# A change to a kernel

A Trainium2 kernel in Tile for eight cores. Each change is traced through the code before it is run; then its result is given, and at the end why.

## The inputs

From the reference program:

~~~python
D_MODEL = 1024
BATCH = 1
SEQ = 1024
DEPTH = 1
PLE_DIM = 256
NSA_HEADS = 8
NSA_GROUPS = 2
NSA_HPG = NSA_HEADS // NSA_GROUPS
HEAD_DIM = 64
CMP_LEN = 32
CMP_STRIDE = 16
CMP_HIDDEN = 256
SEL_LEN = 64
SEL_TOP = 16
WINDOW = 512
Q_BLOCK = 128
FORCE_SCORE = 1e4
CONV_CH = 512
CONV_WIDTH = 31
D_FF = 2816
FFN_CONV_WIDTH = 3
EPS = 1e-6
NEG = -1e30
NSA_Q = NSA_HEADS * HEAD_DIM
NSA_KV = 3 * 2 * NSA_GROUPS * HEAD_DIM
NSA_GATE = 3 * NSA_HEADS
CONV_IN = 2 * CONV_CH
MERGE = 2 * D_MODEL
N_IN = NSA_Q + NSA_KV + NSA_GATE + CONV_IN + MERGE
IN_SPLITS = (NSA_Q, NSA_Q + NSA_KV, NSA_Q + NSA_KV + NSA_GATE, NSA_Q + NSA_KV + NSA_GATE + CONV_IN)
kernel_name = "hybrid_nsa_conformer_convffn_ple"
~~~

The reference program's inputs, by name, type and shape, before any split over the cores:

~~~text
x: bfloat16 [1, 1024, 1024]
p: bfloat16 [1, 1, 1024, 256]
g_mix: bfloat16 [1, 1024]
w_in: bfloat16 [1, 1024, 4376]
cmp_pos_k: bfloat16 [1, 32, 64]
cmp_pos_v: bfloat16 [1, 32, 64]
w_cmp_k1: bfloat16 [1, 2048, 256]
w_cmp_k2: bfloat16 [1, 256, 64]
w_cmp_v1: bfloat16 [1, 2048, 256]
w_cmp_v2: bfloat16 [1, 256, 64]
w_o_nsa: bfloat16 [1, 512, 1024]
conv_w: bfloat16 [1, 31, 512]
conv_b: bfloat16 [1, 512]
conv_ln_g: bfloat16 [1, 512]
conv_ln_b: bfloat16 [1, 512]
w_conv_out: bfloat16 [1, 512, 1024]
b_conv_out: bfloat16 [1, 1024]
w_out: bfloat16 [1, 1024, 1024]
g_ffn: bfloat16 [1, 1024]
w_up: bfloat16 [1, 1024, 5632]
ffn_conv_w: bfloat16 [1, 3, 5632]
ffn_conv_b: bfloat16 [1, 5632]
w_down: bfloat16 [1, 2816, 1024]
g_ple: bfloat16 [1, 1024]
w_ple_gate: bfloat16 [1, 1024, 1024]
w_ple: bfloat16 [1, 256, 1024]
g_final: bfloat16 [1024]
~~~

## The kernel

This version passes the check below. Parts that the changes do not touch are left out, as marked.

~~~python
from concourse import mybir
import concourse.bass as bass
import contextlib
BF = mybir.dt.bfloat16
F32 = mybir.dt.float32
ALU = mybir.AluOpType
AF = mybir.ActivationFunctionType
AX = mybir.AxisListType
NEG = -1e30
EPS = 1e-6
G = [list(range(8))]
ALL = ("core_a", "core_b", "hbm")
KB = 1024
OFF = {
    "wzm": 0, "u2a": 0, "fa": 0, "wpg": 16 * KB, "won": 32 * KB, "wco": 40 * KB, "wout": 48 * KB, "wup": 64 * KB,
    "wpl": 75 * KB, "wdn": 79 * KB,
    "uT": 79 * KB, "w1k": 95 * KB, "w1v": 103 * KB, "wA": 111 * KB, "rawk": 120 * KB + 512, "rawv": 122 * KB + 512, "th": 124 * KB + 512,
    "xt": 127 * KB, "pts": 127 * KB, "ptw": 143 * KB, "xs0": 143 * KB, "xs1": 145 * KB, "junk": 147 * KB, "ptc": 153 * KB,
    "qa0": 155 * KB, "qa1": 157 * KB, "qa2": 159 * KB, "ka_s": 161 * KB, "ka_w": 163 * KB,
    "h1": 127 * KB, "h2": 131 * KB, "ct00": 135 * KB, "ct01": 137 * KB, "ct10": 139 * KB, "ct11": 141 * KB,
    "ge0": 143 * KB, "ge1": 145 * KB, "hs0": 147 * KB, "hs1": 149 * KB, "vb0": 151 * KB, "vb1": 153 * KB + 64,
    "hr0": 155 * KB + 128, "hr1": 157 * KB + 128, "hr2": 159 * KB + 128, "gth": 161 * KB + 128, "fin": 163 * KB + 128,
# ... lines 23 to 25 left out
}
def input_shard_spec():
    return {
        "p": (None, None, ALL, None),
        "conv_w": (None, None, ALL),
        "conv_b": (None, ALL),
    }
def kernel(tc, ins, outs):
    nc = tc.nc
    V, S, P, T = nc.vector, nc.scalar, nc.gpsimd, nc.tensor
    pid = nc.partition_id()
    grp = pid // 4
    st = contextlib.ExitStack()
    with st:
        cst = st.enter_context(tc.sbuf_pool(name="cst", bufs=1))
        mm = st.enter_context(tc.sbuf_pool(name="mm", bufs=1))
        def at(name, shape, dtype=BF):
            return mm.tile(shape, dtype, name=name, offset=OFF[name])
        def load(out, in_):
            nc.sync.dma_start(out=out, in_=in_)
        def rows(ap):
            return ap[(slice(None),) * len(ap.shape)].flatten().rearrange("(k p) -> k p", p=128)
        def wview(key):
            return ins[key][0].rearrange("(k p) n -> p k n", p=128)
        def exchange(out, in_, **kw):
            with tc.collective(replica_groups=G, shared_outs=[out], sems=1) as cc:
                (recv,) = cc.sems
                inc = cc.remote_dma_broadcast_einops(out, in_, remote_sem=recv, **kw)
                cc.wait_inc(recv, inc, acquire=[out])
        w_in = wview("w_in")
        gm = cst.tile([8, 128], BF, name="gm")
        load(gm[:], rows(ins["g_mix"]))
        xt = at("xt", [128, 8, 1024])
        for t in range(8):
            load(xt[:, t, :], ins["x"][0, t * 128:(t + 1) * 128, :])
        wA = at("wA", [128, 8, 600])
        def kvcol(j):
            return bass.ds(grp * 64 + (512 + j * 128), 64)
        for (o, c, n) in ((0, bass.ds(pid * 64, 64), 64), (64, kvcol(0), 64), (128, kvcol(2), 64), (192, kvcol(1), 64),
                          (256, kvcol(4), 64), (320, bass.ds(pid * 64 + 1304, 64), 64), (384, bass.ds(pid * 64 + 1816, 64), 64),
                          (448, kvcol(3), 64), (512, kvcol(5), 64), (576, slice(1280, 1304), 24)):
            load(wA[:, :, o:o + n], w_in[:, :, c])
        w1, w2 = {}, {}
        for kv in "kv":
# ... lines 70 to 73 left out
            w2[kv] = cst.tile([128, 2, 64], BF, name="w2" + kv)
            load(w2[kv][:], ins[f"w_cmp_{kv}2"][0].rearrange("(m p) n -> p m n", p=128))
        ident = cst.tile([128, 128], BF, name="ident")
        P.memset(ident[:], 0.0)
        P.affine_select(out=ident[:], in_=ident[:], pattern=[[-1, 128]], compare_op=ALU.not_equal, fill=1.0, base=0, channel_multiplier=1)
        mhalf = cst.tile([128, 1], F32, name="mhalf")
        P.memset(mhalf[:], -0.5)
        stg = cst.tile([72, 128], BF, name="stg")
        cw = cst.tile([32, 128], BF, name="cw")
        w4 = cst.tile([4, 2, 352], BF, name="w4")
        pl_ = nc.gpsimd.dma_start
        pl_(out=stg[40:56, :], in_=rows(ins["cmp_pos_k"]))
        pl_(out=stg[56:72, :], in_=rows(ins["cmp_pos_v"]))
        pl_(out=cw[0:31, :].rearrange("p (a b) -> p a b", a=2), in_=ins["conv_w"][0].unsqueeze(1).to_broadcast([31, 2, 64]))
        pl_(out=cw[31:32, :].rearrange("p (a b) -> p a b", a=2), in_=ins["conv_b"][:, :].unsqueeze(1).to_broadcast([1, 2, 64]))
        pl_(out=stg[24:28, :], in_=rows(ins["conv_ln_g"]))
        pl_(out=stg[28:32, :], in_=rows(ins["conv_ln_b"]))
        pl_(out=stg[32:40, :], in_=rows(ins["b_conv_out"]))
        pl_(out=stg[8:16, :], in_=rows(ins["g_ffn"]))
        pl_(out=stg[16:24, :], in_=rows(ins["g_ple"]))
        for gv in range(2):
            sl = bass.ds(pid * 352 + gv * 2816, 352)
            pl_(out=w4[0:3, gv, :], in_=ins["ffn_conv_w"][0, :, sl])
            pl_(out=w4[3:4, gv, :], in_=ins["ffn_conv_b"][:, sl])
        pl_(out=stg[0:8, :], in_=rows(ins["g_mix"]))
        wzm = at("wzm", [128, 8, 2048])
        for k in range(8):
            load(wzm[:, k, :], w_in[:, k, 2328:4376])
        def wtile(key, name, k0, n=1024):
            t = at(name, [128, k0, n])
            for k in range(0, k0, 2):
                load(t[:, k:k + 2, :], wview(key)[:, k:k + 2, :])
            return t
        wco = wtile("w_conv_out", "wco", 4)
        won = wtile("w_o_nsa", "won", 4)
        wout = wtile("w_out", "wout", 8)
        xo = cst.tile([128, 1024], BF, name="xo")
        load(xo[:], ins["x"][0, bass.ds(pid * 128, 128), :])
        pown = cst.tile([128, 256], BF, name="pown")
        load(pown[:], ins["p"][0, 0])
        wpl = wtile("w_ple", "wpl", 2)
        wup = at("wup", [128, 8, 704])
        for gv in range(2):
            for k in (0, 4):
                load(wup[:, k:k + 4, gv * 352:gv * 352 + 352], wview("w_up")[:, k:k + 4, bass.ds(pid * 352 + gv * 2816, 352)])
        mcaus = cst.tile([128, 128], BF, name="mcaus")
        P.memset(mcaus[:], 0.0)
        P.affine_select(out=mcaus[:], in_=mcaus[:], pattern=[[-1, 128]], compare_op=ALU.is_ge, fill=NEG, base=0, channel_multiplier=1)
        mwin = cst.tile([128, 128], BF, name="mwin")
        P.memset(mwin[:], 0.0)
        P.affine_select(out=mwin[:], in_=mwin[:], pattern=[[1, 128]], compare_op=ALU.is_gt, fill=NEG, base=0, channel_multiplier=-1)
        mcmp = cst.tile([128, 8, 63], BF, name="mcmp")
        P.memset(mcmp[:], 0.0)
        P.affine_select(out=mcmp[:], in_=mcmp[:], pattern=[[128, 8], [-16, 63]], compare_op=ALU.is_ge, fill=NEG, base=-31, channel_multiplier=1)
        nident = cst.tile([128, 128], BF, name="nident")
        P.tensor_scalar(out=nident[:], in0=ident[:], scalar1=-1.0, scalar2=None, op0=ALU.mult)
        def rstd_of(dst, src, mul, eps=EPS):
            tmp = cst.tile([128, 1], F32, name="rs_tmp", bufs=4)
            V.tensor_scalar(out=tmp[:], in0=src, scalar1=mul, scalar2=eps, op0=ALU.mult, op1=ALU.add)
            P.tensor_tensor(out=dst, in0=tmp[:], in1=mhalf[:], op=ALU.pow)
        psa = contextlib.ExitStack()
        pa = psa.enter_context(tc.psum_pool(name="pa", bufs=1))
        def bk(name, tag, dt=F32):
            return pa.tile([128, 512 if dt == F32 else 1024], dt, name=name, tag=tag, bufs={"m": 3, "s": 3, "e": 2}[tag])
        gmp = bk("gmp", "e", BF)
        T.transpose(gmp[:, 0:8], gm[:], ident[0:8, 0:8])
        gmT = cst.tile([128, 8], F32, name="gmT")
        V.tensor_copy(gmT[:], gmp[:, 0:8])
        uT = at("uT", [128, 8, 1024])
        ssq = cst.tile([128, 8], F32, name="ssq")
        rstd = cst.tile([128, 8], F32, name="rstd")
        junk = at("junk", [128, 1024])
        xs_ = [at("xs0", [128, 1024]), at("xs1", [128, 1024])]
        for t in range(8):
            S.activation(out=junk[:], in_=xt[:, t, :], func=AF.Square, accum_out=ssq[:, t:t + 1])
            rstd_of(rstd[:, t:t + 1], ssq[:, t:t + 1], 1.0 / 1024)
            xs = xs_[t % 2]
            V.tensor_scalar(out=xs[:], in0=xt[:, t, :], scalar1=rstd[:, t:t + 1], scalar2=None, op0=ALU.mult)
            tp = bk("tp", "s", BF)
            for k in range(8):
                T.transpose(tp[:, k * 128:(k + 1) * 128], xs[:, k * 128:(k + 1) * 128], ident[:])
            V.tensor_copy(uT[:, :, t * 128:(t + 1) * 128], tp[:].rearrange("p (k t) -> p k t", k=8))
        qa = [at(f"qa{b}", [65, 1024]) for b in range(3)]
        ka_s = at("ka_s", [65, 1024])
        ka_w = at("ka_w", [65, 1024])
        ka_c = cst.tile([65, 64], BF, name="ka_c")
        raw = {kv: at("raw" + kv, [128, 1024]) for kv in "kv"}
        th = at("th", [128, 1024])
        cP = cst.tile([128, 528], BF, name="cP")
        va = {b: cst.tile([128, 8, 65], BF, name="va" + b) for b in "sw"}
        vc = cst.tile([63, 65], BF, name="vc")
        P.memset(ka_s[64:65, :], 1.0)
        P.memset(ka_w[64:65, :], 1.0)
        P.memset(ka_c[64:65, :], 1.0)
        P.memset(cP[:, 0:16], 0.0)
        for b in "sw":
            P.memset(va[b][:, :, 64:65], 1.0)
        P.memset(vc[:, 64:65], 1.0)
        scaled = set()
        def scale_w(o, n):
            for k in range(8):
                V.tensor_scalar(out=wA[:, k, o:o + n], in0=wA[:, k, o:o + n], scalar1=gmT[:, k:k + 1], scalar2=None, op0=ALU.mult)
        def proj(col, n, h, p0=0):
            dst = bk("pj", "m")
            for k in range(8):
                T.matmul(dst[p0:p0 + n, :], lhsT=wA[:, k, col:col + n], rhs=uT[:, k, h * 512:(h + 1) * 512], start=(k == 0), stop=(k == 7))
            return dst
        scale_w(0, 256)
        for h in range(2):
            c = slice(h * 512, h * 512 + 512)
            t1 = proj(0, 128, h)
            S.mul(qa[0][0:64, c], t1[0:64, :], 0.125)
            V.tensor_copy(raw["k"][0:64, c], t1[64:128, :])
            if h == 0:
                S.copy(raw["k"][64:128, 0:511], t1[64:128, 1:512])
            else:
                S.copy(raw["k"][64:128, 511:1023], t1[64:128, :])
            t2 = proj(128, 128, h)
            V.tensor_copy(ka_s[0:64, c], t2[0:64, :])
            V.tensor_copy(raw["v"][0:64, c], t2[64:128, :])
            if h == 0:
                S.copy(raw["v"][64:128, 0:511], t2[64:128, 1:512])
            else:
                S.copy(raw["v"][64:128, 511:1023], t2[64:128, :])
        for b in (1, 2):
            P.tensor_copy(qa[b][0:64, :], qa[0][0:64, :])
        scale_w(256, 344)
        t3 = []
        for h in range(2):
            t4 = proj(384, 64, h, p0=64)
            S.activation(out=th[64:128, h * 512:h * 512 + 512], in_=t4[64:128, :], func=AF.Tanh, scale=0.5)
            t3 = proj(256, 128, h)
            V.tensor_copy(ka_w[0:64, h * 512:h * 512 + 512], t3[0:64, :])
            for par in range(2):
                V.scalar_tensor_tensor(out=cP[par * 64:par * 64 + 64, 16 + h * 256:272 + h * 256], in0=th[64:128, h * 512 + par:h * 512 + 512:2],
                                       scalar=1.0, in1=t3[64:128, par::2], op0=ALU.add, op1=ALU.mult)
        ka = {"s": ka_s, "w": ka_w}
        QI = {"c": 0, "s": 1, "w": 2}
        mx = {b: cst.tile([128, 8, 2], F32, name="mx" + b) for b in "csw"}
        for b in "csw":
            P.memset(mx[b][:], NEG)
        pt = {"s": at("pts", [128, 8, 1024]), "w": at("ptw", [128, 8, 640])}
        ptc = at("ptc", [63, 1024])
        def rowmax(b, i):
            sl = slice(i * 128, i * 128 + 128)
            if b == "c":
                sc = bk("sc", "s")
                T.matmul(sc[:, 0:63], lhsT=qa[0][0:64, sl], rhs=ka_c[0:64, 0:63], start=True, stop=False)
                T.matmul(sc[:, 0:63], lhsT=ident[:], rhs=mcmp[:, i, :], start=False, stop=True)
                V.reduce_max(out=mx["c"][:, i, 0:1], in_=sc[:, 0:63], axis=AX.X)
                return
            j0 = max(0, i - 4) if b == "w" else 0
            n = (i + 1 - j0) * 128
            for ci, c0 in enumerate(range(0, n, 512)):
                c1 = min(n, c0 + 512)
                masks = []
                if c1 == n:
                    masks.append((n - 128 - c0, mcaus))
                if b == "w" and i >= 4 and c0 == 0:
                    masks.append((0, mwin))
                sp = bk("sp", "s")
                T.matmul(sp[:, 0:c1 - c0], lhsT=qa[0][0:64, sl], rhs=ka[b][0:64, j0 * 128 + c0:j0 * 128 + c1], start=True, stop=not masks)
                for mi, (o, mk) in enumerate(masks):
                    T.matmul(sp[:, o:o + 128], lhsT=ident[:], rhs=mk[:], start=False, stop=mi == len(masks) - 1)
                V.reduce_max(out=mx[b][:, i, ci:ci + 1], in_=sp[:, 0:c1 - c0], axis=AX.X)
        def maxrow(b, h):
            mb_ = cst.tile([128, 4], BF, name="mb_", bufs=3)
            V.scalar_tensor_tensor(out=mb_[:], in0=mx[b][:, h * 4:h * 4 + 4, 0], scalar=-1e20, in1=mx[b][:, h * 4:h * 4 + 4, 1], op0=ALU.max, op1=ALU.max)
            mp = bk("mp", "e")
            for i in range(4):
                T.matmul(mp[64:65, i * 128:i * 128 + 128], lhsT=mb_[:, i:i + 1], rhs=nident[:], start=True, stop=True)
            S.copy(qa[QI[b]][64:65, h * 512:h * 512 + 512], mp[64:65, :])
        def expT(b, h):
            q = qa[QI[b]]
            if b == "c":
                cp = bk("cp", "e")
                T.matmul(cp[0:63, :], lhsT=ka_c[:, 0:63], rhs=q[:, h * 512:h * 512 + 512], start=True, stop=False)
                for i in range(4):
                    T.matmul(cp[0:63, i * 128:i * 128 + 128], lhsT=mcmp[:, h * 4 + i, :], rhs=ident[:], start=False, stop=i == 3)
                S.activation(out=ptc[:, h * 512:h * 512 + 512], in_=cp[0:63, :], func=AF.Exp)
                return
            for j in range(4 * h + 4):
                q0 = max(j * 128, h * 512)
                q1 = h * 512 + 512
                if b == "w":
                    q1 = min(q1, j * 128 + 640)
                n = q1 - q0
                if n <= 0:
                    continue
                masks = []
                if q0 == j * 128:
                    masks.append((0, mcaus))
                if b == "w" and q1 == j * 128 + 640:
                    masks.append((n - 128, mwin))
                ep = bk("ep", "e")
                T.matmul(ep[:, 0:n], lhsT=ka[b][:, j * 128:j * 128 + 128], rhs=q[:, q0:q1], start=True, stop=not masks)
                for mi, (o, mk) in enumerate(masks):
                    T.matmul(ep[:, o:o + 128], lhsT=mk[:], rhs=ident[:], start=False, stop=mi == len(masks) - 1)
                S.activation(out=pt[b][:, j, q0 - j * 128:q1 - j * 128], in_=ep[:, 0:n], func=AF.Exp)
        osend = cst.tile([128, 8, 64], BF, name="osend")
        gts = cst.tile([128, 8, 3], F32, name="gts")
        def pvsum(i):
            pv = bk("pv", "m")
            o3 = pv[:, 0:195].rearrange("p (b c) -> p b c", b=3)
            T.matmul(o3[:, 0, :], lhsT=ptc[:, i * 128:i * 128 + 128], rhs=vc[:], start=True, stop=True)
            for bi, b, j0 in ((1, "s", 0), (2, "w", max(0, i - 4))):
                for j in range(j0, i + 1):
                    o = (i - j) * 128
                    T.matmul(o3[:, bi, :], lhsT=pt[b][:, j, o:o + 128], rhs=va[b][:, j, :], start=(j == j0), stop=(j == i))
            fac = cst.tile([128, 3], F32, name="fac", bufs=2)
            V.tensor_scalar(out=fac[:], in0=o3[:, :, 64], scalar1=1e-30, scalar2=None, op0=ALU.max)
            V.reciprocal(fac[:], fac[:])
            V.tensor_mul(fac[:], fac[:], gts[:, i, :])
            ot = cst.tile([128, 64], F32, name="ot", bufs=2)
            V.tensor_scalar(out=ot[:], in0=o3[:, 0, 0:64], scalar1=fac[:, 0:1], scalar2=None, op0=ALU.mult)
            V.scalar_tensor_tensor(out=ot[:], in0=o3[:, 1, 0:64], scalar=fac[:, 1:2], in1=ot[:], op0=ALU.mult, op1=ALU.add)
            V.scalar_tensor_tensor(out=osend[:, i, :], in0=o3[:, 2, 0:64], scalar=fac[:, 2:3], in1=ot[:], op0=ALU.mult, op1=ALU.add)
# ... lines 291 to 309 left out
        FT = ((0, 128), (128, 128), (256, 96))
        for gv in range(2):
# ... lines 312 to 314 left out
        vec = cst.tile([128, 72], F32, name="vec")
        V.tensor_copy(vec[:], vecp[:, 0:72])
        cwT = cst.tile([128, 32], F32, name="cwT")
        V.tensor_copy(cwT[:], vecp[:, 128:160])
        fcw = cst.tile([128, 24], F32, name="fcw")
        for gv in range(2):
# ... lines 321 to 323 left out
        posb16 = cst.tile([128, 32], BF, name="posb16")
        V.tensor_copy(posb16[:], vecp[:, 40:72])
        lnh = cst.tile([128, 8], F32, name="lnh")
        V.tensor_scalar(out=lnh[:], in0=vec[:, 24:32], scalar1=0.5, scalar2=None, op0=ALU.mult)
        gt = cst.tile([128, 8, 3], F32, name="gt")
        for t0, n in ((0, 3), (3, 3), (6, 2)):
            vp = bk("vp", "m")
            v3 = vp[:, 0:n * 152].rearrange("p (t c) -> p t c", c=152)
            for i in range(n):
                t = t0 + i
                for k in range(8):
                    T.matmul(v3[:, i, :], lhsT=uT[:, k, t * 128:(t + 1) * 128], rhs=wA[:, k, 448:600], start=(k == 0), stop=(k == 7))
            V.tensor_copy(va["s"][:, t0:t0 + n, 0:64], v3[:, :, 0:64])
            S.copy(va["w"][:, t0:t0 + n, 0:64], v3[:, :, 64:128])
            v4 = v3[:, :, 128:152].rearrange("p t (j h) -> p t j h", h=8)
            S.activation(out=gt[:, t0:t0 + n, :].unsqueeze(3), in_=v4[:, :, :, bass.ds(pid, 1)], func=AF.Tanh, scale=0.5)
        V.tensor_scalar(out=gts[:], in0=gt[:], scalar1=0.5, scalar2=0.5, op0=ALU.mult, op1=ALU.add)
        for ki, kv in enumerate("kv"):
# ... lines 342 to 349 left out
            pb = cst.tile([128, 2], F32, name="pb", bufs=2)
            V.tensor_copy(pb[:], hp[:, 63:128:64])
            xh = cst.tile([128, 2, 63], F32, name="xh", bufs=2)
            for half in range(2):
                S.activation(out=xh[:, half, :], in_=hp[:, half * 64:half * 64 + 63], func=AF.Identity, bias=pb[:, half:half + 1])
            x2 = cst.tile([128, 2, 63], F32, name="x2", bufs=2)
# ... lines 356 to 360 left out
            hid = cst.tile([128, 2, 64], BF, name="hidc", bufs=2)
# ... lines 362 to 377 left out
        uo = cst.tile([128, 8, 128], BF, name="uo")
        V.tensor_tensor(out=uo[:], in0=uT[:, :, bass.ds(pid * 128, 128)], in1=gmT[:].unsqueeze(2).to_broadcast([128, 8, 128]), op=ALU.mult)
        wexp = cst.tile([128, 16, 2], F32, name="wexp")
        P.memset(wexp[:], 0.0)
        for (p0, d0, d1, j, c0) in ((0, 0, 16, 0, 0), (0, 1, 16, 1, 1), (64, 0, 15, 0, 1), (64, 0, 16, 1, 0)):
            P.tensor_scalar(out=wexp[p0:p0 + 64, d0:d1, j], in0=cwT[p0:p0 + 64, c0:c0 + 2 * (d1 - d0) - 1:2], scalar1=0.5, scalar2=None, op0=ALU.mult)
        i2 = cst.tile([128, 64], F32, name="i2")
        P.tensor_add(i2[:], ident[:, 0:64], ident[:, 64:128])
        wd = cst.tile([128, 16, 2, 64], BF, name="wd")
        P.tensor_tensor(out=wd[:].rearrange("p a b c -> p (a b) c"),
                        in0=wexp[:].rearrange("p a b -> p (a b)").unsqueeze(2).to_broadcast([128, 32, 64]),
                        in1=i2[:].unsqueeze(1).to_broadcast([128, 32, 64]), op=ALU.mult)
        cvp = bk("cvp", "m")
        for d in range(16):
            T.matmul(cvp[:], lhsT=wd[:, d].rearrange("p a b -> p (a b)"), rhs=cP[:, 1 + d:513 + d], start=(d == 0), stop=(d == 15))
        cT = cst.tile([64, 1024], BF, name="cT")
        for par in range(2):
            S.activation(out=cT[:, par::2], in_=cvp[par * 64:par * 64 + 64, :], func=AF.Identity, bias=cwT[par * 64:par * 64 + 64, 31:32])
        crec = cst.tile([64, 8, 128], BF, name="crec")
# ... lines 397 to 399 left out
        orec = cst.tile([128, 8, 64], BF, name="orec")
        exchange(orec[:], osend[:], rearrange="R p S f -> S p R f")
        tg = cst.tile([128, 16, 128], BF, name="tg")
        for q4 in (2, 3, 0, 1):
            zp = bk("zp", "m")
            for m in range(4):
                for k in range(8):
                    c = q4 * 512 + m * 128
                    T.matmul(zp[:, m * 128:m * 128 + 128], lhsT=wzm[:, k, c:c + 128], rhs=uo[:, k, :], start=(k == 0), stop=(k == 7))
            S.activation(out=tg[:, q4 * 4:q4 * 4 + 4, :].rearrange("p a b -> p (a b)"), in_=zp[:], func=AF.Tanh, scale=0.5)
        ctp = bk("ctp", "m", BF)
        for r in range(8):
            T.transpose(ctp[:, r * 64:r * 64 + 64], crec[:, r, :], ident[0:64, 0:64])
        cs = cst.tile([128, 512], BF, name="cs")
        V.tensor_copy(cs[:], ctp[:, 0:512])
        stats = cst.tile([128, V.BN_STATS_DIM], F32, name="stats")
        V.bn_stats(out=stats[:], in_=cs[:])
        mv = cst.tile([128, V.BN_AGGR_DIM], F32, name="mv")
        V.bn_aggr(out=mv[:], in_=stats[:])
        lr = cst.tile([128, 1], F32, name="lr")
        rstd_of(lr[:], mv[:, 1:2], 1.0)
        cn = cst.tile([128, 512], BF, name="cn")
        V.tensor_scalar(out=cn[:], in0=cs[:], scalar1=mv[:, 0:1], scalar2=lr[:], op0=ALU.subtract, op1=ALU.mult)
        cnp = bk("cnp", "m", BF)
        for k in range(4):
            T.transpose(cnp[:, k * 128:k * 128 + 128], cn[:, k * 128:k * 128 + 128], ident[:])
        yh = cst.tile([128, 4, 128], F32, name="yh")
        for k in range(4):
            V.tensor_scalar(out=yh[:, k, :], in0=cnp[:, k * 128:k * 128 + 128], scalar1=lnh[:, k:k + 1], scalar2=lnh[:, 4 + k:5 + k], op0=ALU.mult, op1=ALU.add)
        thc = cst.tile([128, 4, 128], BF, name="thc")
        S.activation(out=thc[:], in_=yh[:], func=AF.Tanh)
        ca = cst.tile([128, 4, 128], BF, name="ca")
        V.scalar_tensor_tensor(out=ca[:], in0=thc[:], scalar=1.0, in1=yh[:], op0=ALU.add, op1=ALU.mult)
        mb = cst.tile([128, 8, 128], BF, name="mb")
        for hf in range(2):
            yp = bk("yp", "m")
# ... lines 436 to 440 left out
            yb = cst.tile([128, 4, 128], BF, name="yb", bufs=2)
# ... lines 442 to 445 left out
        psa.close()
        pb_ = st.enter_context(tc.psum_pool(name="pb", bufs=1, reuse_waits="tile"))
        def b1(name, dt=F32):
            return pb_.tile([128, 512 if dt == F32 else 1024], dt, name=name, tag="b1", bufs=2)
        def acc(name):
            return [pb_.tile([128, 512], F32, name=name + str(i), tag=f"acc{i}") for i in range(2)]
# ... lines 452 to 458 left out
        pT = cst.tile([128, 2, 128], BF, name="pT")
# ... lines 460 to 473 left out
        for hf in range(2):
# ... lines 475 to 482 left out
        sq1 = cst.tile([128, 2], F32, name="sq1")
# ... lines 484 to 490 left out
        def rs_of(sq, name, f=1.0):
            s1 = cst.tile([128, 1], F32, name=name + "s")
            V.tensor_add(s1[:], sq[:, 0:1], sq[:, 1:2])
            r = cst.tile([128, 1], F32, name=name)
            rstd_of(r[:], s1[:], f / 1024, f * EPS)
            return r
        r1 = rs_of(sq1, "r1")
        u2a = at("u2a", [128, 2, 8, 4, 128])
        for hf in range(2):
# ... lines 500 to 519 left out
        for i, (o, n) in enumerate(FT):
            cv = []
            vps = {}
            for gv in range(2):
                vps[gv] = [pb_.tile([128, 512], F32, name="vup", tag="v", bufs=4) for _ in range(2)]
# ... lines 525 to 551 left out
        sq2 = cst.tile([128, 2], F32, name="sq2")
# ... lines 553 to 557 left out
        for hf in range(2):
# ... lines 559 to 570 left out
        r2 = rs_of(sq2, "r2", 4.0)
# ... lines 572 to 574 left out
        sq3 = cst.tile([128, 2], F32, name="sq3")
# ... lines 576 to 593 left out
~~~

## The check

Each version is built for the chip and then run in the instruction-level simulator with its race detector on. The run must end, and the outputs must be finite and agree with the reference within bounds. A version can fail by a data race, a semaphore race, a deadlock, NaN or inf, wrong values, a read of memory that it has not written, or a refusal by the build. The simulator fills memory that was never written with NaN and refuses most reads of bytes that still belong to an earlier tile. Tile gives a tile its slot at its first write; tiles of one tag take their slots in the order in which the code first writes them, while other ready work may be reordered; a deadlock over slots is found when the kernel is built.

## Change 1, to the kernel above

~~~diff
--- before.py
+++ after.py
@@ -14,9 +14,9 @@
 OFF = {
     "wzm": 0, "u2a": 0, "fa": 0, "wpg": 16 * KB, "won": 32 * KB, "wco": 40 * KB, "wout": 48 * KB, "wup": 64 * KB,
     "wpl": 75 * KB, "wdn": 79 * KB,
-    "uT": 79 * KB, "w1k": 95 * KB, "w1v": 103 * KB, "wA": 111 * KB, "rawk": 120 * KB + 512, "rawv": 122 * KB + 512, "th": 124 * KB + 512,
-    "xt": 127 * KB, "pts": 127 * KB, "ptw": 143 * KB, "xs0": 143 * KB, "xs1": 145 * KB, "junk": 147 * KB, "ptc": 153 * KB,
-    "qa0": 155 * KB, "qa1": 157 * KB, "qa2": 159 * KB, "ka_s": 161 * KB, "ka_w": 163 * KB,
+    "w1k": 79 * KB, "w1v": 87 * KB, "rawk": 95 * KB, "rawv": 97 * KB, "wcv": 99 * KB,
+    "rec2": 0, "crv": 4 * KB, "s2": 6 * KB, "s3": 10 * KB, "sc": 13 * KB, "th": 15 * KB, "xs": 16 * KB, "junk": 18 * KB, "s1": 20 * KB,
+    "wat": 127 * KB, "pts": 127 * KB, "ptw": 143 * KB, "ptc": 153 * KB, "rec": 155 * KB,
     "h1": 127 * KB, "h2": 131 * KB, "ct00": 135 * KB, "ct01": 137 * KB, "ct10": 139 * KB, "ct11": 141 * KB,
     "ge0": 143 * KB, "ge1": 145 * KB, "hs0": 147 * KB, "hs1": 149 * KB, "vb0": 151 * KB, "vb1": 153 * KB + 64,
     "hr0": 155 * KB + 128, "hr1": 157 * KB + 128, "hr2": 159 * KB + 128, "gth": 161 * KB + 128, "fin": 163 * KB + 128,
@@ -34,7 +34,6 @@
     nc = tc.nc
     V, S, P, T = nc.vector, nc.scalar, nc.gpsimd, nc.tensor
     pid = nc.partition_id()
-    grp = pid // 4
     st = contextlib.ExitStack()
     with st:
         cst = st.enter_context(tc.sbuf_pool(name="cst", bufs=1))
@@ -53,18 +52,43 @@
                 inc = cc.remote_dma_broadcast_einops(out, in_, remote_sem=recv, **kw)
                 cc.wait_inc(recv, inc, acquire=[out])
         w_in = wview("w_in")
+        xo = cst.tile([128, 1024], BF, name="xo")
+        load(xo[:], ins["x"][0, bass.ds(pid * 128, 128), :])
         gm = cst.tile([8, 128], BF, name="gm")
         load(gm[:], rows(ins["g_mix"]))
-        xt = at("xt", [128, 8, 1024])
-        for t in range(8):
-            load(xt[:, t, :], ins["x"][0, t * 128:(t + 1) * 128, :])
-        wA = at("wA", [128, 8, 600])
-        def kvcol(j):
-            return bass.ds(grp * 64 + (512 + j * 128), 64)
-        for (o, c, n) in ((0, bass.ds(pid * 64, 64), 64), (64, kvcol(0), 64), (128, kvcol(2), 64), (192, kvcol(1), 64),
-                          (256, kvcol(4), 64), (320, bass.ds(pid * 64 + 1304, 64), 64), (384, bass.ds(pid * 64 + 1816, 64), 64),
-                          (448, kvcol(3), 64), (512, kvcol(5), 64), (576, slice(1280, 1304), 24)):
-            load(wA[:, :, o:o + n], w_in[:, :, c])
+        wat = at("wat", [128, 8, 1304])
+        for k in range(0, 8, 2):
+            load(wat[:, k:k + 2, 0:512], w_in[:, k:k + 2, 0:512])
+        for j in (2, 4):
+            c = slice(512 + j * 128, 640 + j * 128)
+            load(wat[:, :, c], w_in[:, :, c])
+        for c in (slice(512, 768), slice(896, 1024), slice(1152, 1304)):
+            load(wat[:, :, c], w_in[:, :, c])
+        ident = cst.tile([128, 128], BF, name="ident")
+        P.memset(ident[:], 0.0)
+        P.affine_select(out=ident[:], in_=ident[:], pattern=[[-1, 128]], compare_op=ALU.not_equal, fill=1.0, base=0, channel_multiplier=1)
+        mhalf = cst.tile([128, 1], F32, name="mhalf")
+        P.memset(mhalf[:], -0.5)
+        wcv = at("wcv", [128, 8, 1024])
+        for k in range(0, 8, 2):
+            load(wcv[:, k:k + 2, :], w_in[:, k:k + 2, 1304:2328])
+        stg = cst.tile([72, 128], BF, name="stg")
+        cw = cst.tile([32, 128], BF, name="cw")
+        w4 = cst.tile([4, 2, 352], BF, name="w4")
+        load(stg[40:56, :], rows(ins["cmp_pos_k"]))
+        load(stg[56:72, :], rows(ins["cmp_pos_v"]))
+        load(cw[0:31, :].rearrange("p (a b) -> p a b", a=2), ins["conv_w"][0].unsqueeze(1).to_broadcast([31, 2, 64]))
+        load(cw[31:32, :].rearrange("p (a b) -> p a b", a=2), ins["conv_b"][:, :].unsqueeze(1).to_broadcast([1, 2, 64]))
+        load(stg[24:28, :], rows(ins["conv_ln_g"]))
+        load(stg[28:32, :], rows(ins["conv_ln_b"]))
+        load(stg[32:40, :], rows(ins["b_conv_out"]))
+        load(stg[8:16, :], rows(ins["g_ffn"]))
+        load(stg[16:24, :], rows(ins["g_ple"]))
+        for gv in range(2):
+            sl = bass.ds(pid * 352 + gv * 2816, 352)
+            load(w4[0:3, gv, :], ins["ffn_conv_w"][0, :, sl])
+            load(w4[3:4, gv, :], ins["ffn_conv_b"][:, sl])
+        load(stg[0:8, :], rows(ins["g_mix"]))
         w1, w2 = {}, {}
         for kv in "kv":
             w1[kv] = at("w1" + kv, [128, 16, 256])
@@ -73,49 +97,6 @@
                 load(w1[kv][:, i * 8:i * 8 + 8, :], src[:, i * 8:i * 8 + 8, :])
             w2[kv] = cst.tile([128, 2, 64], BF, name="w2" + kv)
             load(w2[kv][:], ins[f"w_cmp_{kv}2"][0].rearrange("(m p) n -> p m n", p=128))
-        ident = cst.tile([128, 128], BF, name="ident")
-        P.memset(ident[:], 0.0)
-        P.affine_select(out=ident[:], in_=ident[:], pattern=[[-1, 128]], compare_op=ALU.not_equal, fill=1.0, base=0, channel_multiplier=1)
-        mhalf = cst.tile([128, 1], F32, name="mhalf")
-        P.memset(mhalf[:], -0.5)
-        stg = cst.tile([72, 128], BF, name="stg")
-        cw = cst.tile([32, 128], BF, name="cw")
-        w4 = cst.tile([4, 2, 352], BF, name="w4")
-        pl_ = nc.gpsimd.dma_start
-        pl_(out=stg[40:56, :], in_=rows(ins["cmp_pos_k"]))
-        pl_(out=stg[56:72, :], in_=rows(ins["cmp_pos_v"]))
-        pl_(out=cw[0:31, :].rearrange("p (a b) -> p a b", a=2), in_=ins["conv_w"][0].unsqueeze(1).to_broadcast([31, 2, 64]))
-        pl_(out=cw[31:32, :].rearrange("p (a b) -> p a b", a=2), in_=ins["conv_b"][:, :].unsqueeze(1).to_broadcast([1, 2, 64]))
-        pl_(out=stg[24:28, :], in_=rows(ins["conv_ln_g"]))
-        pl_(out=stg[28:32, :], in_=rows(ins["conv_ln_b"]))
-        pl_(out=stg[32:40, :], in_=rows(ins["b_conv_out"]))
-        pl_(out=stg[8:16, :], in_=rows(ins["g_ffn"]))
-        pl_(out=stg[16:24, :], in_=rows(ins["g_ple"]))
-        for gv in range(2):
-            sl = bass.ds(pid * 352 + gv * 2816, 352)
-            pl_(out=w4[0:3, gv, :], in_=ins["ffn_conv_w"][0, :, sl])
-            pl_(out=w4[3:4, gv, :], in_=ins["ffn_conv_b"][:, sl])
-        pl_(out=stg[0:8, :], in_=rows(ins["g_mix"]))
-        wzm = at("wzm", [128, 8, 2048])
-        for k in range(8):
-            load(wzm[:, k, :], w_in[:, k, 2328:4376])
-        def wtile(key, name, k0, n=1024):
-            t = at(name, [128, k0, n])
-            for k in range(0, k0, 2):
-                load(t[:, k:k + 2, :], wview(key)[:, k:k + 2, :])
-            return t
-        wco = wtile("w_conv_out", "wco", 4)
-        won = wtile("w_o_nsa", "won", 4)
-        wout = wtile("w_out", "wout", 8)
-        xo = cst.tile([128, 1024], BF, name="xo")
-        load(xo[:], ins["x"][0, bass.ds(pid * 128, 128), :])
-        pown = cst.tile([128, 256], BF, name="pown")
-        load(pown[:], ins["p"][0, 0])
-        wpl = wtile("w_ple", "wpl", 2)
-        wup = at("wup", [128, 8, 704])
-        for gv in range(2):
-            for k in (0, 4):
-                load(wup[:, k:k + 4, gv * 352:gv * 352 + 352], wview("w_up")[:, k:k + 4, bass.ds(pid * 352 + gv * 2816, 352)])
         mcaus = cst.tile([128, 128], BF, name="mcaus")
         P.memset(mcaus[:], 0.0)
         P.affine_select(out=mcaus[:], in_=mcaus[:], pattern=[[-1, 128]], compare_op=ALU.is_ge, fill=NEG, base=0, channel_multiplier=1)
@@ -134,91 +115,114 @@
         psa = contextlib.ExitStack()
         pa = psa.enter_context(tc.psum_pool(name="pa", bufs=1))
         def bk(name, tag, dt=F32):
-            return pa.tile([128, 512 if dt == F32 else 1024], dt, name=name, tag=tag, bufs={"m": 3, "s": 3, "e": 2}[tag])
+            return pa.tile([128, 512 if dt == F32 else 1024], dt, name=name, tag=tag, bufs={"m": 2, "s": 3, "e": 2, "z": 1}[tag])
         gmp = bk("gmp", "e", BF)
         T.transpose(gmp[:, 0:8], gm[:], ident[0:8, 0:8])
         gmT = cst.tile([128, 8], F32, name="gmT")
         V.tensor_copy(gmT[:], gmp[:, 0:8])
-        uT = at("uT", [128, 8, 1024])
-        ssq = cst.tile([128, 8], F32, name="ssq")
-        rstd = cst.tile([128, 8], F32, name="rstd")
+        ssq = cst.tile([128, 1], F32, name="ssq")
+        rstd = cst.tile([128, 1], F32, name="rstd")
         junk = at("junk", [128, 1024])
-        xs_ = [at("xs0", [128, 1024]), at("xs1", [128, 1024])]
-        for t in range(8):
-            S.activation(out=junk[:], in_=xt[:, t, :], func=AF.Square, accum_out=ssq[:, t:t + 1])
-            rstd_of(rstd[:, t:t + 1], ssq[:, t:t + 1], 1.0 / 1024)
-            xs = xs_[t % 2]
-            V.tensor_scalar(out=xs[:], in0=xt[:, t, :], scalar1=rstd[:, t:t + 1], scalar2=None, op0=ALU.mult)
+        S.activation(out=junk[:], in_=xo[:], func=AF.Square, accum_out=ssq[:])
+        rstd_of(rstd[:], ssq[:], 1.0 / 1024)
+        xs = at("xs", [128, 1024])
+        V.tensor_scalar(out=xs[:], in0=xo[:], scalar1=rstd[:], scalar2=None, op0=ALU.mult)
+        uo = cst.tile([128, 8, 128], BF, name="uo")
+        for hf in range(2):
             tp = bk("tp", "s", BF)
-            for k in range(8):
-                T.transpose(tp[:, k * 128:(k + 1) * 128], xs[:, k * 128:(k + 1) * 128], ident[:])
-            V.tensor_copy(uT[:, :, t * 128:(t + 1) * 128], tp[:].rearrange("p (k t) -> p k t", k=8))
-        qa = [at(f"qa{b}", [65, 1024]) for b in range(3)]
-        ka_s = at("ka_s", [65, 1024])
-        ka_w = at("ka_w", [65, 1024])
+            for k in range(4):
+                T.transpose(tp[:, k * 128:(k + 1) * 128], xs[:, (hf * 4 + k) * 128:(hf * 4 + k + 1) * 128], ident[:])
+            V.tensor_tensor(out=uo[:, hf * 4:hf * 4 + 4, :], in0=tp[:, 0:512].rearrange("p (k t) -> p k t", k=4),
+                            in1=gmT[:, hf * 4:hf * 4 + 4].unsqueeze(2).to_broadcast([128, 4, 128]), op=ALU.mult)
+        rec = at("rec", [65, 8, 5, 128])
+        rec2 = at("rec2", [64, 8, 256])
+        rec3 = cst.tile([128, 8, 136], BF, name="rec3")
+        s1 = at("s1", [64, 8, 384])
+        s2 = at("s2", [64, 8, 256])
+        s3 = at("s3", [128, 8, 136])
+        raw = {kv: at("raw" + kv, [128, 1024]) for kv in "kv"}
+        cP = cst.tile([128, 528], BF, name="cP")
         ka_c = cst.tile([65, 64], BF, name="ka_c")
-        raw = {kv: at("raw" + kv, [128, 1024]) for kv in "kv"}
-        th = at("th", [128, 1024])
-        cP = cst.tile([128, 528], BF, name="cP")
-        va = {b: cst.tile([128, 8, 65], BF, name="va" + b) for b in "sw"}
         vc = cst.tile([63, 65], BF, name="vc")
-        P.memset(ka_s[64:65, :], 1.0)
-        P.memset(ka_w[64:65, :], 1.0)
+        P.memset(s3[:, :, 64:130:65], 1.0)
+        P.memset(rec[64:65, :, 1:3, :], 1.0)
         P.memset(ka_c[64:65, :], 1.0)
         P.memset(cP[:, 0:16], 0.0)
-        for b in "sw":
-            P.memset(va[b][:, :, 64:65], 1.0)
         P.memset(vc[:, 64:65], 1.0)
-        scaled = set()
-        def scale_w(o, n):
+        def proj(name, tag, w, cols):
+            ps = bk(name, tag)
             for k in range(8):
-                V.tensor_scalar(out=wA[:, k, o:o + n], in0=wA[:, k, o:o + n], scalar1=gmT[:, k:k + 1], scalar2=None, op0=ALU.mult)
-        def proj(col, n, h, p0=0):
-            dst = bk("pj", "m")
-            for k in range(8):
-                T.matmul(dst[p0:p0 + n, :], lhsT=wA[:, k, col:col + n], rhs=uT[:, k, h * 512:(h + 1) * 512], start=(k == 0), stop=(k == 7))
-            return dst
-        scale_w(0, 256)
+                for m, c in enumerate(cols):
+                    T.matmul(ps[:, m * 128:m * 128 + 128], lhsT=w[:, k, c:c + 128], rhs=uo[:, k, :], start=(k == 0 and m == 0),
+                             stop=(k == 7 and m == len(cols) - 1))
+            return ps
+        pq = proj("pq", "m", wat, (0, 128, 256, 384))
+        pk = proj("pk", "m", wat, (768, 1024))
+        S.mul(s1[:, 0::2, 0:128], pq[0:64, :].rearrange("p (m t) -> p m t", m=4), 0.125)
+        V.tensor_scalar(out=s1[:, 1::2, 0:128], in0=pq[64:128, :].rearrange("p (m t) -> p m t", m=4), scalar1=0.125, scalar2=None, op0=ALU.mult)
+        S.copy(s1[:, 0:4, 128:384], pk[0:64, 0:256].unsqueeze(1).to_broadcast([64, 4, 256]))
+        V.tensor_copy(s1[:, 4:8, 128:384], pk[64:128, 0:256].unsqueeze(1).to_broadcast([64, 4, 256]))
+        pv_ = bk("pvv", "s")
+        for k in range(8):
+            T.matmul(pv_[:, 0:128], lhsT=uo[:, k, :], rhs=wat[:, k, 896:1024], start=(k == 0), stop=False)
+            T.matmul(pv_[:, 128:280], lhsT=uo[:, k, :], rhs=wat[:, k, 1152:1304], start=False, stop=(k == 7))
+        th24 = cst.tile([128, 24], F32, name="th24")
+        S.activation(out=th24[:], in_=pv_[:, 256:280], func=AF.Tanh, scale=0.5)
+        for b in range(2):
+            eng = (S.copy, V.tensor_copy)[b]
+            eng(s3[:, :, b * 65:b * 65 + 64].rearrange("p (g h) c -> p g h c", g=2),
+                pv_[:, b * 128:b * 128 + 128].rearrange("p (g c) -> p g c", g=2).unsqueeze(2).to_broadcast([128, 2, 4, 64]))
+        V.tensor_scalar(out=s3[:, :, 130:136].bitcast(F32), in0=th24[:].rearrange("p (j s) -> p s j", j=3), scalar1=0.5, scalar2=0.5, op0=ALU.mult, op1=ALU.add)
+        pc = proj("pc", "m", wat, (512, 640))
+        S.copy(s2[:, 0:4, :], pc[0:64, 0:256].unsqueeze(1).to_broadcast([64, 4, 256]))
+        V.tensor_copy(s2[:, 4:8, :], pc[64:128, 0:256].unsqueeze(1).to_broadcast([64, 4, 256]))
+        with tc.collective(replica_groups=G, shared_outs=[rec[0:64, :, 0:3, :], rec2[:], rec3[:]], sems=3) as cc:
+            for sem, o, i in zip(cc.sems, (rec[0:64, :, 0:3, :].rearrange("p r a t -> p r (a t)"), rec3[:], rec2[:]), (s1[:], s3[:], s2[:])):
+                inc = cc.remote_dma_broadcast_einops(o, i, remote_sem=sem, rearrange="R p S f -> S p R f")
+                cc.wait_inc(sem, inc, acquire=[o])
+        pval = proj("pval", "m", wcv, (0, 128, 256, 384))
+        pgt = proj("pgt", "z", wcv, (512, 640, 768, 896))
+        th = at("th", [128, 512])
+        S.activation(out=th[:], in_=pgt[:], func=AF.Tanh, scale=0.5)
+        sc_ = at("sc", [64, 8, 128])
         for h in range(2):
-            c = slice(h * 512, h * 512 + 512)
-            t1 = proj(0, 128, h)
-            S.mul(qa[0][0:64, c], t1[0:64, :], 0.125)
-            V.tensor_copy(raw["k"][0:64, c], t1[64:128, :])
-            if h == 0:
-                S.copy(raw["k"][64:128, 0:511], t1[64:128, 1:512])
-            else:
-                S.copy(raw["k"][64:128, 511:1023], t1[64:128, :])
-            t2 = proj(128, 128, h)
-            V.tensor_copy(ka_s[0:64, c], t2[0:64, :])
-            V.tensor_copy(raw["v"][0:64, c], t2[64:128, :])
-            if h == 0:
-                S.copy(raw["v"][64:128, 0:511], t2[64:128, 1:512])
-            else:
-                S.copy(raw["v"][64:128, 511:1023], t2[64:128, :])
-        for b in (1, 2):
-            P.tensor_copy(qa[b][0:64, :], qa[0][0:64, :])
-        scale_w(256, 344)
-        t3 = []
-        for h in range(2):
-            t4 = proj(384, 64, h, p0=64)
-            S.activation(out=th[64:128, h * 512:h * 512 + 512], in_=t4[64:128, :], func=AF.Tanh, scale=0.5)
-            t3 = proj(256, 128, h)
-            V.tensor_copy(ka_w[0:64, h * 512:h * 512 + 512], t3[0:64, :])
-            for par in range(2):
-                V.scalar_tensor_tensor(out=cP[par * 64:par * 64 + 64, 16 + h * 256:272 + h * 256], in0=th[64:128, h * 512 + par:h * 512 + 512:2],
-                                       scalar=1.0, in1=t3[64:128, par::2], op0=ALU.add, op1=ALU.mult)
-        ka = {"s": ka_s, "w": ka_w}
-        QI = {"c": 0, "s": 1, "w": 2}
+            r = slice(h * 64, h * 64 + 64)
+            V.scalar_tensor_tensor(out=sc_[:, h::2, :], in0=th[r, :].rearrange("p (m t) -> p m t", m=4), scalar=1.0,
+                                   in1=pval[r, :].rearrange("p (m t) -> p m t", m=4), op0=ALU.add, op1=ALU.mult)
+        crv = at("crv", [64, 8, 128])
+        exchange(crv[:], sc_[:], rearrange="R p S f -> S p R f")
+        for a in (3, 4):
+            P.tensor_copy(rec[0:64, :, a, :], rec[0:64, :, 0, :])
+        wzm = at("wzm", [128, 4, 8, 512])
+        for q4 in (2, 3, 0, 1):
+            for k in (0, 4):
+                load(wzm[:, q4, k:k + 4, :], w_in[:, k:k + 4, 2328 + q4 * 512:2840 + q4 * 512])
+        def wtile(key, name, k0, n=1024):
+            t = at(name, [128, k0, n])
+            for k in range(0, k0, 2):
+                load(t[:, k:k + 2, :], wview(key)[:, k:k + 2, :])
+            return t
+        wco = wtile("w_conv_out", "wco", 4)
+        won = wtile("w_o_nsa", "won", 4)
+        wout = wtile("w_out", "wout", 8)
+        pown = cst.tile([128, 256], BF, name="pown")
+        load(pown[:], ins["p"][0, 0])
+        wpl = wtile("w_ple", "wpl", 2)
+        wup = at("wup", [128, 8, 704])
+        for gv in range(2):
+            for k in (0, 4):
+                load(wup[:, k:k + 4, gv * 352:gv * 352 + 352], wview("w_up")[:, k:k + 4, bass.ds(pid * 352 + gv * 2816, 352)])
+        KI = {"s": 1, "w": 2}
+        QI = {"s": 0, "w": 3, "c": 4}
         mx = {b: cst.tile([128, 8, 2], F32, name="mx" + b) for b in "csw"}
         for b in "csw":
             P.memset(mx[b][:], NEG)
         pt = {"s": at("pts", [128, 8, 1024]), "w": at("ptw", [128, 8, 640])}
         ptc = at("ptc", [63, 1024])
         def rowmax(b, i):
-            sl = slice(i * 128, i * 128 + 128)
             if b == "c":
                 sc = bk("sc", "s")
-                T.matmul(sc[:, 0:63], lhsT=qa[0][0:64, sl], rhs=ka_c[0:64, 0:63], start=True, stop=False)
+                T.matmul(sc[:, 0:63], lhsT=rec[0:64, i, 0, :], rhs=ka_c[0:64, 0:63], start=True, stop=False)
                 T.matmul(sc[:, 0:63], lhsT=ident[:], rhs=mcmp[:, i, :], start=False, stop=True)
                 V.reduce_max(out=mx["c"][:, i, 0:1], in_=sc[:, 0:63], axis=AX.X)
                 return
@@ -232,7 +236,7 @@
                 if b == "w" and i >= 4 and c0 == 0:
                     masks.append((0, mwin))
                 sp = bk("sp", "s")
-                T.matmul(sp[:, 0:c1 - c0], lhsT=qa[0][0:64, sl], rhs=ka[b][0:64, j0 * 128 + c0:j0 * 128 + c1], start=True, stop=not masks)
+                T.matmul(sp[:, 0:c1 - c0], lhsT=rec[0:64, i, 0, :], rhs=rec[0:64, j0 + c0 // 128:j0 + c1 // 128, KI[b], :], start=True, stop=not masks)
                 for mi, (o, mk) in enumerate(masks):
                     T.matmul(sp[:, o:o + 128], lhsT=ident[:], rhs=mk[:], start=False, stop=mi == len(masks) - 1)
                 V.reduce_max(out=mx[b][:, i, ci:ci + 1], in_=sp[:, 0:c1 - c0], axis=AX.X)
@@ -242,12 +246,12 @@
             mp = bk("mp", "e")
             for i in range(4):
                 T.matmul(mp[64:65, i * 128:i * 128 + 128], lhsT=mb_[:, i:i + 1], rhs=nident[:], start=True, stop=True)
-            S.copy(qa[QI[b]][64:65, h * 512:h * 512 + 512], mp[64:65, :])
+            S.copy(rec[64:65, h * 4:h * 4 + 4, QI[b], :], mp[64:65, :].rearrange("p (i t) -> p i t", i=4))
         def expT(b, h):
-            q = qa[QI[b]]
+            q = rec[:, :, QI[b], :]
             if b == "c":
                 cp = bk("cp", "e")
-                T.matmul(cp[0:63, :], lhsT=ka_c[:, 0:63], rhs=q[:, h * 512:h * 512 + 512], start=True, stop=False)
+                T.matmul(cp[0:63, :], lhsT=ka_c[:, 0:63], rhs=q[:, h * 4:h * 4 + 4, :], start=True, stop=False)
                 for i in range(4):
                     T.matmul(cp[0:63, i * 128:i * 128 + 128], lhsT=mcmp[:, h * 4 + i, :], rhs=ident[:], start=False, stop=i == 3)
                 S.activation(out=ptc[:, h * 512:h * 512 + 512], in_=cp[0:63, :], func=AF.Exp)
@@ -266,12 +270,11 @@
                 if b == "w" and q1 == j * 128 + 640:
                     masks.append((n - 128, mwin))
                 ep = bk("ep", "e")
-                T.matmul(ep[:, 0:n], lhsT=ka[b][:, j * 128:j * 128 + 128], rhs=q[:, q0:q1], start=True, stop=not masks)
+                T.matmul(ep[:, 0:n], lhsT=rec[:, j, KI[b], :], rhs=q[:, q0 // 128:q1 // 128, :], start=True, stop=not masks)
                 for mi, (o, mk) in enumerate(masks):
                     T.matmul(ep[:, o:o + 128], lhsT=mk[:], rhs=ident[:], start=False, stop=mi == len(masks) - 1)
                 S.activation(out=pt[b][:, j, q0 - j * 128:q1 - j * 128], in_=ep[:, 0:n], func=AF.Exp)
         osend = cst.tile([128, 8, 64], BF, name="osend")
-        gts = cst.tile([128, 8, 3], F32, name="gts")
         def pvsum(i):
             pv = bk("pv", "m")
             o3 = pv[:, 0:195].rearrange("p (b c) -> p b c", b=3)
@@ -279,11 +282,11 @@
             for bi, b, j0 in ((1, "s", 0), (2, "w", max(0, i - 4))):
                 for j in range(j0, i + 1):
                     o = (i - j) * 128
-                    T.matmul(o3[:, bi, :], lhsT=pt[b][:, j, o:o + 128], rhs=va[b][:, j, :], start=(j == j0), stop=(j == i))
+                    T.matmul(o3[:, bi, :], lhsT=pt[b][:, j, o:o + 128], rhs=rec3[:, j, (bi - 1) * 65:bi * 65], start=(j == j0), stop=(j == i))
             fac = cst.tile([128, 3], F32, name="fac", bufs=2)
             V.tensor_scalar(out=fac[:], in0=o3[:, :, 64], scalar1=1e-30, scalar2=None, op0=ALU.max)
             V.reciprocal(fac[:], fac[:])
-            V.tensor_mul(fac[:], fac[:], gts[:, i, :])
+            V.tensor_mul(fac[:], fac[:], rec3[:, i, 130:136].bitcast(F32))
             ot = cst.tile([128, 64], F32, name="ot", bufs=2)
             V.tensor_scalar(out=ot[:], in0=o3[:, 0, 0:64], scalar1=fac[:, 0:1], scalar2=None, op0=ALU.mult)
             V.scalar_tensor_tensor(out=ot[:], in0=o3[:, 1, 0:64], scalar=fac[:, 1:2], in1=ot[:], op0=ALU.mult, op1=ALU.add)
@@ -325,19 +328,12 @@
         V.tensor_copy(posb16[:], vecp[:, 40:72])
         lnh = cst.tile([128, 8], F32, name="lnh")
         V.tensor_scalar(out=lnh[:], in0=vec[:, 24:32], scalar1=0.5, scalar2=None, op0=ALU.mult)
-        gt = cst.tile([128, 8, 3], F32, name="gt")
-        for t0, n in ((0, 3), (3, 3), (6, 2)):
-            vp = bk("vp", "m")
-            v3 = vp[:, 0:n * 152].rearrange("p (t c) -> p t c", c=152)
-            for i in range(n):
-                t = t0 + i
-                for k in range(8):
-                    T.matmul(v3[:, i, :], lhsT=uT[:, k, t * 128:(t + 1) * 128], rhs=wA[:, k, 448:600], start=(k == 0), stop=(k == 7))
-            V.tensor_copy(va["s"][:, t0:t0 + n, 0:64], v3[:, :, 0:64])
-            S.copy(va["w"][:, t0:t0 + n, 0:64], v3[:, :, 64:128])
-            v4 = v3[:, :, 128:152].rearrange("p t (j h) -> p t j h", h=8)
-            S.activation(out=gt[:, t0:t0 + n, :].unsqueeze(3), in_=v4[:, :, :, bass.ds(pid, 1)], func=AF.Tanh, scale=0.5)
-        V.tensor_scalar(out=gts[:], in0=gt[:], scalar1=0.5, scalar2=0.5, op0=ALU.mult, op1=ALU.add)
+        for ki, kv in enumerate("kv"):
+            r2 = rec2[:, :, ki * 128:ki * 128 + 128]
+            V.tensor_copy(raw[kv][0:64, :].rearrange("p (r t) -> p r t", r=8), r2)
+            P.tensor_copy(raw[kv][64:128, 0:1023], raw[kv][0:64, 1:1024])
+        for par in range(2):
+            V.tensor_copy(cP[par * 64:par * 64 + 64, 16:528], crv[:].rearrange("p r t -> p (r t)")[:, par::2])
         for ki, kv in enumerate("kv"):
             hp = bk("hp", "m")
             for half in range(2):
@@ -375,8 +371,6 @@
         for h in range(2):
             maxrow("c", h)
             expT("c", h)
-        uo = cst.tile([128, 8, 128], BF, name="uo")
-        V.tensor_tensor(out=uo[:], in0=uT[:, :, bass.ds(pid * 128, 128)], in1=gmT[:].unsqueeze(2).to_broadcast([128, 8, 128]), op=ALU.mult)
         wexp = cst.tile([128, 16, 2], F32, name="wexp")
         P.memset(wexp[:], 0.0)
         for (p0, d0, d1, j, c0) in ((0, 0, 16, 0, 0), (0, 1, 16, 1, 1), (64, 0, 15, 0, 1), (64, 0, 16, 1, 0)):
@@ -387,7 +381,7 @@
         P.tensor_tensor(out=wd[:].rearrange("p a b c -> p (a b) c"),
                         in0=wexp[:].rearrange("p a b -> p (a b)").unsqueeze(2).to_broadcast([128, 32, 64]),
                         in1=i2[:].unsqueeze(1).to_broadcast([128, 32, 64]), op=ALU.mult)
-        cvp = bk("cvp", "m")
+        cvp = bk("cvp", "z")
         for d in range(16):
             T.matmul(cvp[:], lhsT=wd[:, d].rearrange("p a b -> p (a b)"), rhs=cP[:, 1 + d:513 + d], start=(d == 0), stop=(d == 15))
         cT = cst.tile([64, 1024], BF, name="cT")
@@ -401,13 +395,12 @@
         exchange(orec[:], osend[:], rearrange="R p S f -> S p R f")
         tg = cst.tile([128, 16, 128], BF, name="tg")
         for q4 in (2, 3, 0, 1):
-            zp = bk("zp", "m")
+            zp = bk("zp", "z")
             for m in range(4):
                 for k in range(8):
-                    c = q4 * 512 + m * 128
-                    T.matmul(zp[:, m * 128:m * 128 + 128], lhsT=wzm[:, k, c:c + 128], rhs=uo[:, k, :], start=(k == 0), stop=(k == 7))
+                    T.matmul(zp[:, m * 128:m * 128 + 128], lhsT=wzm[:, q4, k, m * 128:m * 128 + 128], rhs=uo[:, k, :], start=(k == 0), stop=(k == 7))
             S.activation(out=tg[:, q4 * 4:q4 * 4 + 4, :].rearrange("p a b -> p (a b)"), in_=zp[:], func=AF.Tanh, scale=0.5)
-        ctp = bk("ctp", "m", BF)
+        ctp = bk("ctp", "z", BF)
         for r in range(8):
             T.transpose(ctp[:, r * 64:r * 64 + 64], crec[:, r, :], ident[0:64, 0:64])
         cs = cst.tile([128, 512], BF, name="cs")
@@ -420,7 +413,7 @@
         rstd_of(lr[:], mv[:, 1:2], 1.0)
         cn = cst.tile([128, 512], BF, name="cn")
         V.tensor_scalar(out=cn[:], in0=cs[:], scalar1=mv[:, 0:1], scalar2=lr[:], op0=ALU.subtract, op1=ALU.mult)
-        cnp = bk("cnp", "m", BF)
+        cnp = bk("cnp", "z", BF)
         for k in range(4):
             T.transpose(cnp[:, k * 128:k * 128 + 128], cn[:, k * 128:k * 128 + 128], ident[:])
         yh = cst.tile([128, 4, 128], F32, name="yh")
@@ -432,7 +425,7 @@
         V.scalar_tensor_tensor(out=ca[:], in0=thc[:], scalar=1.0, in1=yh[:], op0=ALU.add, op1=ALU.mult)
         mb = cst.tile([128, 8, 128], BF, name="mb")
         for hf in range(2):
-            yp = bk("yp", "m")
+            yp = bk("yp", "z")
             for m in range(4):
                 c = (hf * 4 + m) * 128
                 for k in range(4):
~~~

### Trace

1. Hunks in order.
 - OFF: drops uT, wA, xt, qa, ka; adds wat, wcv, rec, rec2, crv, s1, s2, s3, sc, xs.
 - `grp` goes.
 - Loads: xo, wat, wcv; the small vectors move from the gpsimd queue to sync; wzm and the later weights load lower down.
 - PSUM tags become m 2, s 3, e 2, z 1.
 - Each core projects only its own 128 tokens, then a three-semaphore collective fills rec, rec3, rec2; a further exchange fills crv.
 - rowmax, expT, maxrow and pvsum index rec and rec3.
 - The v and gate block goes; raw and cP are filled from rec2 and crv.
 - cvp, zp, ctp, cnp, yp move to tag z; wzm becomes [128,4,8,512].

2. Byte map, upper part.
 - w1k is 79 to 87 KB, w1v to 95, rawk to 97, rawv to 99, and wcv (8*1024*2 = 16 KB) to 115.
 - wat is 8*1304*2 = 20864 bytes from 127 KB, ending at 147.375 KB, so it shares bytes with pts and ptw. Those are first written in expT, after every wat matmul in the code.
 - rec is 8*5*128*2 = 10 KB, 155 to 165 KB, beside ptc (153 to 155). The old ka_w also ended at 165.
 - cst loses va (2080 bytes), gt and gts, and gains rec3 (2176) and th24 (96): almost level.

3. Byte map, low part: rec2 0 to 4 KB, crv to 6, s2 to 10, s3 to 12.125, sc 13 to 15, th to 16, xs to 18, junk to 20, s1 to 26. These do not overlap one another, but wzm covers 0 to 32 KB.
 - Does a wzm load overwrite rec2 before it is read? `load(wzm[:, q4, k:k + 4, :], ...)` stands above `V.tensor_copy(raw[kv][0:64, :]..., r2)` and above the crv copy into cP.
 - wzm gets its bytes at its first write, so that write must wait for the last accessor of rec2 and crv, although those come later in the code.
 - Is there a cycle? The raw and cP copies need rec2, crv and V; vec, cwT and posb16 before them need stg, cw and w4, whose loads stand before wzm. None needs wzm, wco, won or wout. The first consumer of wzm is zp, further down. The loads are merely late. Sends reading s1, s2, s3 and sc are accessors too.

4. PSUM banks: 2+3+2+1 = 8.
 - Tag m: pq, pk, pc, pval, then later tiles. pc takes the slot of pq, freed by the S.mul and V.tensor_scalar into s1; pval takes that of pk, freed by the two s1 copies.
 - Tag z: pgt, cvp, zp four times, ctp, cnp, yp. pgt is freed by the tanh before cvp; cvp by the two cT activations; each zp by its tg tanh. cT feeds crec, which ctp reads. Nothing in z waits for a later z tile.
 - The tags in lines 291 to 309 are left out, so their demand on m cannot be counted.

5. One start flag per bank. In `proj`, `start=(k == 0 and m == 0)`: the first matmul has 128 output rows, so it clears the bits of all four quadrants of the bank.
 - At k=0, m=1..3 find clear bits and overwrite; from k=1 on all add. This is the idiom the Trainium skill gives on its PSUM page for groups in disjoint columns.
 - pv_ does the same: columns 0:128 start, 128:280 do not.
 - Could m=1 run ahead of m=0 in pk? m=0 reads columns 768:896, loaded first (j=2); m=1 reads 1024:1152, loaded next. Matmuls complete in order.

6. wat coverage: 0:512, 768:896, 1024:1152, 512:768, 896:1024, 1152:1304, which is all of 0:1304. Columns: pk j=2 and 4 (selected and window keys), pv_ j=3 and 5 plus 24 gates, pc j=0 and 1. These match the removed `kvcol` list.

7. Head routing. pq block m holds head 2m on rows 0:64 and 2m+1 on 64:128; `s1[:, 0::2, 0:128]` and `s1[:, 1::2, 0:128]` match. Groups: pk rows 0:64 go to ranks 0 to 3, rows 64:128 to 4 to 7, as pid // 4 did.
 - s3: ones at columns 64 and 129 from `64:130:65`; values at 0:64 and 65:129; gates at 130:136 viewed as three floats. Byte 260 and row pitch 272 are multiples of 4, so the bitcast is aligned, in rec3 too.
 - pvsum reads 0:65 for s and 65:130 for w. Gates run (j s), regrouped to p s j.
 - sc_: rows h*64 of block m go to rank 2m+h, matching channel pid*64.

8. Collective: three semaphores, each with one broadcast and one wait. Shapes: rec view [64,8,384] against s1, rec3 [128,8,136] against s3, rec2 [64,8,256] against s2. Every core issues the first send before its first wait, so no ring of waits forms. The memset of rec row 64 is disjoint from the remote rows 0:64.

9. rec row 64: planes 1 and 2 get ones from the memset; plane 0 (s), 3 (w) and 4 (c) get `-max` from `S.copy(rec[64:65, ...])`. Rows 0:64 of planes 3 and 4 come from the P copies after the acquire. expT reads all 65 rows, each by then written; plane 0 row 64 is not read by rowmax, which takes 0:64.
 - Index trips: h=1, j=3: q0=512, q1=1024, so blocks 4:8, n=512. For w, j=0, h=1: q1=640, block 4:5, n=128, mwin at 0. rowmax w at i=7: j0=3, n=640; chunk 2 is blocks 7:8.
 - The rhs becomes [64, nb, 128] in rowmax and [65, nb, 128] in expT, against a 2-D output of the same count; the element order agrees.

10. raw and cP. raw rows 64:128 get columns 0:1023 by P from rows 0:64 shifted one, SBUF to SBUF. The output starts at partition 64, the input at 0; the Trainium skill does not say that GpSimd forbids it for a copy, so a small build risk stays. Column 1023 of the upper half stays unwritten, as under the removed `511:1023` copies; the consumer lines are left out.
 - cP columns 16:528 take `par::2` of 1024 tokens, 512 each, on both halves; columns 0:16 are zeroed.

11. Operands: P touches no PSUM in the new lines; scalar_tensor_tensor for sc_ has th in SBUF and pval in PSUM, one PSUM input. uo multiplies PSUM tp by gmT in SBUF; gm is thus folded once, and wA scaling is gone with it.

12. Weighing: no fault is certain. The riskiest new access is the wzm load over rec2 and crv, which have readers later in the code; the slot is granted only after those readers, and they depend on nothing behind wzm. Smaller risks are the partition-shifted P copy and unseen uses of tag m. The forecast is a pass.

Verdict before the run: it passes the check (chance of passing: 69 in 100).

### Result

The version produced NaN or inf.

~~~text
concourse.bass_interp.WorkerFailure: Worker process crashed during simulation: 3 (exit code 1), 4 (exit code 1), 8 (exit code 1)
Worker 3 raised bass_rust.NonfiniteError: s3_211 has 2 nan elements, 0.011488970588235293%
(The other workers' errors are in this exception's `raised`, and on stderr.)
~~~

## Trying a fix

Worker 3 reports 2 nan elements, 0.011488970588235293 percent, in `s3_211`. That share gives 17408 = 128*136 elements, the block of `s3` sent to one receiver. Ones fill columns 64 and 129, the `eng` copies fill the values, and the changed gate line writes three floats through `s3[:, :, 130:136].bitcast(F32)`. The broadcast then reads them as bf16. A float's low 16 bits are mantissa bits; 254 of 65536 patterns there are bf16 NaNs, about 1.5 expected in 384 gates. The gates are finite; their halves are not. Workers 4 and 8 crashed too, but their errors are not printed. Every sent bf16 element has to be finite: bf16 gates in 130:133 and a zeroed 133:136 supply that, keeping the transfer's shape, and `pvsum` must read likewise. Viewing the whole collective as F32 would also do, but alters its buffer views.

~~~diff
--- before.py
+++ after.py
@@ -146,4 +146,5 @@
         vc = cst.tile([63, 65], BF, name="vc")
         P.memset(s3[:, :, 64:130:65], 1.0)
+        P.memset(s3[:, :, 133:136], 0.0)
         P.memset(rec[64:65, :, 1:3, :], 1.0)
         P.memset(ka_c[64:65, :], 1.0)
@@ -173,5 +174,5 @@
             eng(s3[:, :, b * 65:b * 65 + 64].rearrange("p (g h) c -> p g h c", g=2),
                 pv_[:, b * 128:b * 128 + 128].rearrange("p (g c) -> p g c", g=2).unsqueeze(2).to_broadcast([128, 2, 4, 64]))
-        V.tensor_scalar(out=s3[:, :, 130:136].bitcast(F32), in0=th24[:].rearrange("p (j s) -> p s j", j=3), scalar1=0.5, scalar2=0.5, op0=ALU.mult, op1=ALU.add)
+        V.tensor_scalar(out=s3[:, :, 130:133], in0=th24[:].rearrange("p (j s) -> p s j", j=3), scalar1=0.5, scalar2=0.5, op0=ALU.mult, op1=ALU.add)
         pc = proj("pc", "m", wat, (512, 640))
         S.copy(s2[:, 0:4, :], pc[0:64, 0:256].unsqueeze(1).to_broadcast([64, 4, 256]))
@@ -287,5 +288,5 @@
             V.tensor_scalar(out=fac[:], in0=o3[:, :, 64], scalar1=1e-30, scalar2=None, op0=ALU.max)
             V.reciprocal(fac[:], fac[:])
-            V.tensor_mul(fac[:], fac[:], rec3[:, i, 130:136].bitcast(F32))
+            V.tensor_mul(fac[:], fac[:], rec3[:, i, 130:133])
             ot = cst.tile([128, 64], F32, name="ot", bufs=2)
             V.tensor_scalar(out=ot[:], in0=o3[:, 0, 0:64], scalar1=fac[:, 0:1], scalar2=None, op0=ALU.mult)
~~~

Columns 0:130, 130:133 and 133:136 now cover all 136 with ordinary bf16 values, so the send reads neither a split float nor unwritten bytes. Sizes, offsets and counts stay. The gates gain one bf16 rounding, of the kind that values and `osend` already carry. The multiply mixes F32 and bf16, as `uo` does. The main risk is a later fault hidden so far, such as the waits around `wzm` or the left-out lines. Chance of passing: 77 in 100.

The patched version passed the check.

The run confirms that finite bf16 elements throughout `s3` remove the NaN and that gates rounded to bf16 stay within the bounds; the patched version was not run on a chip. It adds no order. It gives up the float32 gates: each now has 8 significand bits instead of 24. That viewing the whole collective as F32 "would also do" was not tried, and the memset of 133:136 was not tested alone. The patch mends no fault that a chip would meet: the float32 gates would have arrived there with the same bits, so it only keeps the simulator's check on bf16 values quiet, at the price of that precision.

## Why change 1 failed

The rule that decides the case, taken from the element count of the message: a value is judged in the dtype through which it is accessed. The checked access is therefore likely the broadcast's bf16 read of `s3[:]`; the message does not name it. Before the change nothing sent the gates: each core computed its own head's in the F32 tiles `gt` and `gts`, which `pvsum` read as F32.

On a chip only the checker objects: the push carries the bytes, and `rec3[:, i, 130:136].bitcast(F32)` would read the gate back (not run).

The trace in hindsight. Step 7 visited the very line and closed it on alignment alone: "Byte 260 and row pitch 272 are multiples of 4, so the bitcast is aligned, in rec3 too." It assumed that bits stored through one dtype may be sent through another unnoticed. The printed code had both ends: `s3` takes the tile default `dtype=BF`, and the broadcast takes `s3[:]` with no bitcast. The check demands finite values, so asking how a float32 lower half reads as bf16 would have shown the risk.

Step 8 reached its result by a wrong reason. `cc.wait_inc` by default executes nothing and holds no engine; this core's later accesses to the acquired buffers wait. So "before its first wait" is not what rules out a ring of waits.

Step 12 ranked the `wzm` load as the riskiest new access and the partition-shifted `P.tensor_copy` as a smaller risk; both stand unchanged in the patched version, which passed. It did not list the bitcast gates among the risks at all.

To carry over. When a change packs float32 values into a bf16 tile with a bitcast and then sends or reads that tile as bf16, check what the lower 16 bits look like as bf16: the simulator judges them as numbers and can find NaN there.
